# A change to a kernel

A Trainium2 kernel in Tile. Each change is traced through the code before it is run; then its result is given, and at the end why.

## The inputs

From the reference program:

~~~python
D_MODEL = 1024
BATCH = 1
SEQ = 1024
DEPTH = 2
CHUNK = 64
N_EVEN = (DEPTH + 1) // 2
N_ODD = DEPTH // 2
EPS = 1e-6
S5_WIDTH = D_MODEL
S5_GROUP = 16
S5_GROUPS = S5_WIDTH // S5_GROUP
S5_STATE = 64
RET_HEADS = 8
RET_DK = D_MODEL // (2 * RET_HEADS)
RET_DV = D_MODEL // RET_HEADS
RET_QK = RET_HEADS * RET_DK
RET_WIDTH = RET_HEADS * RET_DV
ROPE_BASE = 10000.0
AB_IN = 2 * S5_WIDTH + 2 * RET_QK + 2 * RET_WIDTH
AB_MIX = S5_WIDTH + RET_WIDTH
CONV_WIDTH = D_MODEL
CONV_K = 31
C_IN = 3 * CONV_WIDTH
kernel_name = 'hybrid_s5_retention_conformer_conv'
_drawn_inputs = setup_inputs
def setup_inputs(seed: int = 0) -> dict:
    key = jax.random.key(seed)
    ks = jax.random.split(key, 24)
    f32 = jnp.float32
    nrm = lambda k, shape, s: jax.random.normal(k, shape, f32) * s
    G, N, H = S5_GROUPS, S5_STATE, S5_GROUP
    a_re = -0.5 + nrm(ks[4], (N_EVEN, G, N), 0.01)
    a_im = math.pi * jnp.arange(N, dtype=f32)[None, None, :] + nrm(ks[5], (N_EVEN, G, N), 0.01)
    log_dt = jax.random.uniform(ks[6], (N_EVEN, G), f32, math.log(1e-3), math.log(1e-1))
    return {
        'x': nrm(ks[0], (BATCH, SEQ, D_MODEL), 1.0),
        'norm_g': 1.0 + nrm(ks[1], (DEPTH, D_MODEL), 0.01),
        'final_g': 1.0 + nrm(ks[2], (D_MODEL,), 0.01),
        'w_in_ab': nrm(ks[3], (N_EVEN, D_MODEL, AB_IN), D_MODEL ** -0.5),
        's5_a_re': a_re,
        's5_a_im': a_im,
        's5_log_dt': log_dt,
        's5_b_re': nrm(ks[7], (N_EVEN, G, N, H), (2.0 * H) ** -0.5),
        's5_b_im': nrm(ks[8], (N_EVEN, G, N, H), (2.0 * H) ** -0.5),
        's5_c_re': nrm(ks[9], (N_EVEN, G, H, N), (2.0 * N) ** -0.5),
        's5_c_im': nrm(ks[10], (N_EVEN, G, H, N), (2.0 * N) ** -0.5),
        's5_d': nrm(ks[11], (N_EVEN, S5_WIDTH), 1.0),
        's5_glu_w': nrm(ks[12], (N_EVEN, S5_WIDTH, S5_WIDTH), S5_WIDTH ** -0.5),
        's5_glu_b': nrm(ks[13], (N_EVEN, S5_WIDTH), 0.01),
        'w_out_ab': nrm(ks[14], (N_EVEN, AB_MIX, D_MODEL), AB_MIX ** -0.5),
        'w_in_c': nrm(ks[15], (N_ODD, D_MODEL, C_IN), D_MODEL ** -0.5),
        'conv_w': nrm(ks[16], (N_ODD, CONV_K, CONV_WIDTH), CONV_K ** -0.5),
        'conv_b': nrm(ks[17], (N_ODD, CONV_WIDTH), 0.01),
        'conv_ln_g': 1.0 + nrm(ks[18], (N_ODD, CONV_WIDTH), 0.01),
        'conv_ln_b': nrm(ks[19], (N_ODD, CONV_WIDTH), 0.01),
        'w_out_c': nrm(ks[20], (N_ODD, CONV_WIDTH, D_MODEL), CONV_WIDTH ** -0.5),
    }
def setup_inputs(seed=0):
    import zlib
    import numpy as np
    out = dict(_drawn_inputs(seed))
    spreads = {}
    factors = {'norm_g': 5.542,
     'final_g': 30.85,
     's5_a_re': 64.0,
     's5_a_im': 50.504,
     's5_log_dt': 51.168,
     's5_b_re': 64.0,
     's5_b_im': 64.0,
     's5_c_re': 64.0,
     's5_c_im': 64.0,
     's5_glu_b': 8.0,
     'conv_b': 8.0,
     'conv_ln_g': 49.534,
     'conv_ln_b': 47.93}
    for name, (base, spread) in spreads.items():
        noise = np.random.default_rng([zlib.crc32(name.encode()), seed]).standard_normal(out[name].shape)
        drawn = base * np.exp(spread * noise) if base else spread * noise
        out[name] = __import__('jax').numpy.asarray(drawn.astype(out[name].dtype))
    for name, factor in factors.items():
        out[name] = (out[name] * factor).astype(out[name].dtype)
    return out
~~~

## The kernel

This version passes the check below. Parts that the changes do not touch are left out, as marked.

~~~python
import math
from contextlib import ExitStack
import numpy as np
import concourse.bass as bass
import concourse.tile as tile
from concourse import mybir
from concourse.masks import make_identity
F32 = mybir.dt.float32
F32R = mybir.dt.float32r
I32 = mybir.dt.int32
AF = mybir.ActivationFunctionType
ALU = mybir.AluOpType
PSUM = bass.MemoryType.PSUM
DRAM = bass.MemoryType.DRAM
P = 128
D = 1024
T = 1024
KB = 8
HALF = 512
NH = 8
EPS = 1e-6
CONV_K = 31
MAGIC = 12582912.0
V_NG0, V_NG1, V_FG, V_GLUB, V_CB, V_LNG, V_LNB = range(7)
class Trunk:
    def __init__(self, ctx, tc, A, out, dbg=None):
        self.ctx, self.tc, self.nc, self.A, self.out = ctx, tc, tc.nc, A, out
        self.dbg = dbg or {}
    def pool(self, name, bufs=1, space=None, stack=None):
        kw = {"space": space} if space is not None else {}
        return (stack or self.ctx).enter_context(self.tc.tile_pool(name=name, bufs=bufs, **kw))
    def bank(self, name, aux=True):
        p = self.ps_aux if aux else self.ps_mm
        return p.tile([P, HALF], F32, name=name, tag="aux" if aux else "mm")
    def vec(self, which, kb):
        return self.vecs[:, which * KB + kb: which * KB + kb + 1]
    def plan(self):
        A = self.A
        seq = [(A["w_ab"][nb], f"u{nb}") for nb in range(8)]
        seq += [(A["w_ab"][nb], f"g{nb}") for nb in range(8, 24)]
        for p in range(4):
            seq += [(A["w_ab"][28 + p], f"k{p}"), (A["w_ab"][24 + p], f"q{p}")]
            seq += [(A["w_v"][2 * p + i], f"v{p}_{i}") for i in range(2)]
        seq += [(A["w_glu"][nb], f"glu{nb}") for nb in range(8)]
        def wo(h):
            return [q for nb in range(8) for q in ((A["w_out"][nb], f"wos{nb}_{h}"),
                                                   (A["w_out"][8 + nb], f"wor{nb}_{h}"))]
        def ab(h):
            return [q for nb in range(8) for q in ((A["w_c"][8 + nb], f"cb{nb}_{h}"),
                                                   (A["w_c"][nb], f"ca{nb}_{h}"))]
        seq += wo(0) + ab(0) + wo(1) + ab(1)
        seq += [(A["w_c"][16 + nb], f"cg{nb}_{h}") for h in range(2) for nb in range(8)]
        seq += [(A["w_out_c"][nb], f"woc{nb}_{h}") for h in range(2) for nb in range(8)]
        self.wseq, self.wissued, self.wgot = seq, {}, 0
    def wnext(self, name, ahead=2):
        assert self.wseq[self.wgot][1] == name, (self.wseq[self.wgot][1], name)
        for i in range(self.wgot, min(self.wgot + ahead + 1, len(self.wseq))):
            if i not in self.wissued:
                self.wissued[i] = self.wload(*self.wseq[i])
        self.wgot += 1
        return self.wissued.pop(self.wgot - 1)
    def wload(self, src, name):
        nc = self.nc
        wf = self.wp.tile([P, D], F32, name=f"wf_{name}", tag="wf", bufs=3)
        nc.sync.dma_start(wf[:], src.rearrange("p k n -> p (k n)"))
        wh = self.wp.tile([P, KB, P], F32R, name=f"wh_{name}", tag="wh", bufs=3)
        wl = self.wp.tile([P, KB, P], F32R, name=f"wl_{name}", tag="wl", bufs=3)
        fl = "p k n -> p (k n)"
        nc.scalar.copy(wh[:].rearrange(fl), wf[:])
        nc.gpsimd.tensor_tensor(wl[:].rearrange(fl), wf[:], wh[:].rearrange(fl).bitcast(F32),
                                op=ALU.subtract)
        return wh, wl
    def mm3(self, ps, w, kb, x, start, stop):
        nc = self.nc
        wh, wl = w
        xh, xl = x
        nc.tensor.matmul(ps, wh[:, kb, :], xh, start=start, stop=False)
        nc.tensor.matmul(ps, wh[:, kb, :], xl, start=False, stop=False)
        nc.tensor.matmul(ps, wl[:, kb, :], xh, start=False, stop=stop)
    def gemm(self, ps, w, xs):
        for kb in range(KB):
            self.mm3(ps, w, kb, (xs[kb][0][:], xs[kb][1][:]), kb == 0, kb == KB - 1)
    def op_tile(self, pool, tag, name):
        return pool.tile([P, HALF], F32R, name=name, tag=tag)
    def run(self):
        tc, nc, A = self.tc, self.nc, self.A
        self.ps_mm = self.pool("ps_mm", 3, PSUM)
        self.cp = self.pool("cp")
        self.wp = self.pool("wp")
        self.opA = self.pool("opA", 16)
        self.dram = self.pool("dram", 1, DRAM)
        self.vecs = self.cp.tile([P, 7 * KB], F32, name="vecs")
        nc.sync.dma_start(self.vecs[:], A["vecs"])
        self.ident = self.cp.tile([P, P], F32, name="ident")
        make_identity(nc, self.ident)
        self.ones = self.cp.tile([P, P], F32, name="ones")
        nc.vector.memset(self.ones[:], 1.0)
        self.epst = self.cp.tile([P, 1], F32, name="epst")
        nc.vector.memset(self.epst[:], EPS)
        dt = lambda n, shape: self.dram.tile(shape, F32, name=n)
# ... lines 101 to 117 left out
    def layer0_front(self, st):
        tc, nc, A = self.tc, self.nc, self.A
# ... lines 120 to 122 left out
        ev = self.pool("ev", 1, stack=early)
# ... lines 124 to 127 left out
        acc = ev.tile([P, T], F32, name="sqacc")
        for kb in range(KB):
            xt = ev.tile([P, T], F32, name=f"x_{kb}", tag="xin", bufs=2)
            nc.sync.dma_start(xt[:], A["xT"][kb])
            g = self.vec(V_NG0, kb)
            sq = acc if kb == 0 else ev.tile([P, T], F32, name=f"sq_{kb}", tag="sq", bufs=2)
# ... lines 134 to 146 left out
        self.R = self.mid.tile([P, T], F32, name="R0")
        for h in range(2):
            c = slice(h * HALF, (h + 1) * HALF)
            self.rstd(self.R[:, c], [acc[:, c]], ev, f"r0_{h}")
        rt = self.bank("rt_ps")
        for b in range(8):
            nc.tensor.matmul(rt[:, b:b + 1], acc[:, b * P:(b + 1) * P], self.ones[:, 0:1],
                             start=True, stop=True)
        self.Rtok = self.cp.tile([P, 8], F32, name="Rtok")
        rs = ev.tile([P, 8], F32, name="rts")
        nc.scalar.activation(rs[:], rt[:, :8], AF.Sqrt, scale=1.0 / D, bias=self.epst[:])
        nc.vector.reciprocal(self.Rtok[:], rs[:])
        self.s5_params(sp, ev)
        early.close()
        self.s5 = self.pool("s5w", 1, stack=st)
        def scaled(nb, w, name, cb):
            for h in range(2):
                ps = self.bank(f"mm_{name}_{h}", aux=False)
                self.gemm(ps[:], w, xs[h])
                cb(h, ps)
        def u_block(nb, w):
            ut = uv.tile([P, 8, P], F32, name=f"ut_{nb}", tag="ut", bufs=2)
            def evac(h, ps):
                r = self.R[:, h * HALF:(h + 1) * HALF]
                nc.vector.tensor_tensor(ut[:, :, h * 64:(h + 1) * 64],
                                        ps[:].rearrange("p (m j) -> p j m", j=8),
                                        r.rearrange("p (m j) -> p j m", j=8), op=ALU.mult)
            scaled(nb, w, f"u{nb}", evac)
            nc.sync.dma_start(self.u_d[nb * P:(nb + 1) * P], ut[:])
        def gate_block(nb, w, dst):
            gt = uv.tile([P, T], F32, name=f"gt_{nb}", tag="ut", bufs=2)
            def evac(h, ps):
                c = slice(h * HALF, (h + 1) * HALF)
                nc.vector.tensor_tensor(gt[:, c], ps[:], self.R[:, c], op=ALU.mult)
                nc.scalar.activation(gt[:, c], gt[:, c], AF.Silu)
            scaled(nb, w, f"g{nb}", evac)
            k = nb % 8
            nc.sync.dma_start(dst[k * P:(k + 1) * P], gt[:])
        for nb in range(8):
            u_block(nb, self.wnext(f"u{nb}"))
        for nb in range(8, 24):
            if nb % 2 == 0:
                self.s5_batch((nb - 8) // 2)
            gate_block(nb, self.wnext(f"g{nb}"), self.gs_d if nb < 16 else self.gr_d)
    def rstd(self, dst, parts, pool, name, eps=True):
        nc = self.nc
        ps = self.bank(f"{name}_ps")
        n = len(parts)
        for i, a in enumerate(parts):
            nc.tensor.matmul(ps[:], self.ones[:], a, start=i == 0, stop=i == n - 1)
        s = pool.tile([P, HALF], F32, name=f"{name}_s", tag="rstd_s", bufs=1)
        nc.scalar.activation(s[:], ps[:], AF.Sqrt, scale=1.0 / D, bias=self.epst[:])
        nc.vector.reciprocal(dst, s[:])
    def s5_params(self, sp, tp):
        nc, A = self.nc, self.A
        v = nc.vector
        n_ = [0]
        NP = 32
        def t(shape=(NP,), dt=F32, keep=None):
            n_[0] += 1
            if keep:
                return sp.tile([P, *shape], dt, name=keep)
            return tp.tile([P, *shape], dt, name=f"s5t{n_[0]}", tag=f"s5t_{'x'.join(map(str, shape))}_{dt}",
                           bufs=8)
        def ts(o, a, s1, op0, s2=None, op1=None):
            if s2 is None:
                v.tensor_scalar(o[:], a, s1, None, op0=op0)
            else:
                v.tensor_scalar(o[:], a, s1, s2, op0=op0, op1=op1)
            return o
        def tt(o, a, b, op, eng=v):
            eng.tensor_tensor(o, a, b, op=op)
        def load(name, shape, pool=sp):
            q = pool.tile([P, *shape], F32, name=f"s5_{name}")
            nc.sync.dma_start(q[:], A[name])
            return q
        prm = load("s5_prm", (3, NP))
        are, aim, ldt = prm[:, 0, :], prm[:, 1, :], prm[:, 2, :]
        br, bi = load("s5_br", (NP, 16), tp), load("s5_bi", (NP, 16), tp)
        self.cr, self.nci = load("s5_cr", (NP, 16)), load("s5_ci", (NP, 16))
        self.cbr, self.cbni = load("s5_cbr", (NP, 32)), load("s5_cbi", (NP, 32))
        self.shm = load("s5_shift", (8, P))
        self.m01 = load("s5_m01", (P,))
        v.tensor_scalar(self.nci[:], self.nci[:], -1.0, None, op0=ALU.mult)
        v.tensor_scalar(self.cbni[:], self.cbni[:], -1.0, None, op0=ALU.mult)
        def expf(x_ap, keep=None):
            x = t()
            ts(x, x_ap, -87.33, ALU.max, 88.37, ALU.min)
# ... lines 235 to 252 left out
        live = t()
# ... lines 254 to 277 left out
        cq = t((2, NP))
        ts(cq, aq[:], -1.0, ALU.mult, 1.0, ALU.add)
        ts(aq, aq[:], -1.0, ALU.mult, 2.0, ALU.add)
        sq = t((2, NP))
# ... lines 282 to 302 left out
        def cmul(orr, oi, ar, ai, brr, bii, shape, eng=v):
            t1, t2, t3, t4 = t(shape), t(shape), t(shape), t(shape)
            tt(t1[:], ar, brr, ALU.mult, eng)
            tt(t2[:], ai, bii, ALU.mult, eng)
            tt(t3[:], ar, bii, ALU.mult, eng)
            tt(t4[:], ai, brr, ALU.mult, eng)
            tt(orr, t1[:], t2[:], ALU.subtract, eng)
            tt(oi, t3[:], t4[:], ALU.add, eng)
# ... lines 311 to 351 left out
        x1 = [tp.tile([P, NP, 16], F32, name=f"s5bb{i}", tag="s5bb", bufs=4) for i in range(4)]
        gp = nc.gpsimd
# ... lines 354 to 366 left out
        def grow(er, ei, top):
            n = 1
            while n < top:
                m = min(n, top - n)
                b2 = lambda q: q[:, n, :].unsqueeze(1).broadcast_to([P, m, NP])
                cmul(er[:, n + 1:n + m + 1, :], ei[:, n + 1:n + m + 1, :], er[:, 1:m + 1, :],
                     ei[:, 1:m + 1, :], b2(er), b2(ei), (m, NP))
                n += m
# ... lines 375 to 378 left out
        self.e1 = (e1r, e1i)
        self.e2 = (e2r, e2i)
    def s5_batch(self, B):
        nc, w = self.nc, self.s5
        gp, v = nc.gpsimd, nc.vector
        q0 = 4 * B
        qs = slice(q0, q0 + 4)
        def big(name, tag, bufs, dt=F32):
            return w.tile([P, 4, P], dt, name=f"{name}_{B}", tag=tag, bufs=bufs)
        def outer(o_r, o_i, ar, ai, br, bi, view, eng, sub_i=False):
            tg = "tmpP" if eng is gp else "tmpV"
            f = lambda t: view(t[:])
            t1, t2 = big("t1" + tg, tg, 4), big("t2" + tg, tg, 4)
            eng.tensor_tensor(f(t1), ar, br, op=ALU.mult)
            eng.tensor_tensor(f(t2), ai, bi, op=ALU.mult)
            eng.tensor_tensor(o_r[:], t1[:], t2[:], op=ALU.subtract)
            t3, t4 = big("t3" + tg, tg, 4), big("t4" + tg, tg, 4)
            eng.tensor_tensor(f(t3), ar, bi, op=ALU.mult)
            eng.tensor_tensor(f(t4), ai, br, op=ALU.mult)
            eng.tensor_tensor(o_i[:], t3[:], t4[:], op=ALU.add)
        U = w.tile([P, 8, P], F32, name=f"U_{B}", tag="U", bufs=2)
# ... lines 400 to 430 left out
        V = []
# ... lines 432 to 457 left out
        gp.tensor_tensor(c1(t1), c0(zz[0]), c0(Tc), op=ALU.mult)
        gp.tensor_tensor(c1(t2), c0(zz[1]), c0(Ts), op=ALU.mult)
        t3, t4 = big("d3", "tmpP", 4), big("d4", "tmpP", 4)
        gp.tensor_tensor(c1(t3), c0(zz[0]), c0(Ts), op=ALU.mult)
        gp.tensor_tensor(c1(t4), c0(zz[1]), c0(Tc), op=ALU.mult)
# ... lines 463 to 471 left out
        Kt = w.tile([P, P], F32, name=f"Kt_{B}", tag="Kt", bufs=1)
        dd = w.tile([P, P], F32, name=f"dd_{B}", tag="dd", bufs=2)
        nc.sync.dma_start(dd[:], self.A["s5_dd"][:, B, :])
        v.tensor_tensor(Kt[:], kp[:, :P], dd[:], op=ALU.add)
        W1 = w.tile([P, P, 8], F32, name=f"W1_{B}", tag="W1", bufs=1)
# ... lines 477 to 482 left out
        yb = w.tile([P, 4, 2, P], F32, name=f"yb_{B}", tag="yb", bufs=1)
# ... lines 484 to 496 left out
    def y_pass(self, rp, cb):
        nc = self.nc
        rows = slice(cb * P, (cb + 1) * P)
        yt = rp.tile([P, 8, P], F32, name=f"yp_{cb}", tag="yp", bufs=1)
        nc.sync.dma_start(yt[:], self.y_d[rows])
        yn = rp.tile([P, P, 8], F32, name=f"yn_{cb}", tag="ynt", bufs=1)
# ... lines 503 to 505 left out
        gt = rp.tile([P, T], F32, name=f"gsl_{cb}", tag="gsl", bufs=1)
# ... lines 507 to 509 left out
    def retention(self, st):
        nc, A = self.nc, self.A
        rp = self.pool("ret", 1, stack=st)
        self.rp = rp
        self.rk = rp.tile([P, 2, T], F32, name="ropek")
        nc.sync.dma_start(self.rk[:], A["rope_k"])
        self.mask = rp.tile([P, NH, P], F32, name="retmask")
        nc.sync.dma_start(self.mask[:], A["ret_mask"])
        self.kdec = rp.tile([P, NH, 64], F32, name="kdec")
        nc.sync.dma_start(self.kdec[:], A["ret_kdec"])
        self.g128 = rp.tile([P, 4], F32, name="g128")
# ... lines 521 to 527 left out
    def ret_proj(self, pair):
        nc, A, rp = self.nc, self.A, self.rp
        rq = rp.tile([P, 2, T], F32, name=f"ropeq_{pair}", tag="ropeq", bufs=1)
        nc.sync.dma_start(rq[:], A["rope_q"][pair])
        res = []
        for nm, nb, tab in (("k", 28 + pair, self.rk), ("q", 24 + pair, rq)):
            w = self.wnext(f"{nm}{pair}")
            raw = rp.tile([P, T], F32, name=f"{nm}raw_{pair}", tag="raw", bufs=2)
            swp = rp.tile([P, T], F32, name=f"{nm}swp_{pair}", tag="swp", bufs=1)
            o = rp.tile([P, T], F32, name=f"{nm}rot_{pair}", tag=f"{nm}rot", bufs=1)
# ... lines 538 to 552 left out
        vt = rp.tile([P, 8, 256], F32, name=f"v_{pair}", tag="v", bufs=2)
# ... lines 554 to 566 left out
    def ret_heads(self, pair, K, Q, V):
        nc, rp = self.nc, self.rp
        v = nc.vector
        kt = rp.tile([P, 8, P], F32, name=f"kt_{pair}", tag="kt", bufs=1)
# ... lines 571 to 578 left out
        S = rp.tile([P, 8, P], F32, name=f"S_{pair}", tag="S", bufs=1)
# ... lines 580 to 599 left out
        sc = [rp.tile([P, 8, P], F32, name=f"sc{hh}_{pair}", tag=f"sc{hh}", bufs=1) for hh in range(2)]
# ... lines 601 to 610 left out
        for hh in range(2):
            h = 2 * pair + hh
            r = slice(64 * hh, 64 * hh + 64)
            gt = rp.tile([P, T], F32, name=f"grl_{h}", tag="grl", bufs=2)
            nc.sync.dma_start(gt[:], self.gr_d[h * P:(h + 1) * P])
            for hf in range(2):
# ... lines 617 to 623 left out
                st6 = rp.tile([P, 4, 6], F32, name=f"st_{h}_{hf}", tag="bst", bufs=2)
                mv = rp.tile([P, 4, 2], F32, name=f"mv_{h}_{hf}", tag="bmv", bufs=2)
# ... lines 626 to 628 left out
                sd = rp.tile([P, 4], F32, name=f"sd_{h}_{hf}", tag="bsd", bufs=2)
                nc.scalar.activation(sd[:], mv[:, :, 1], AF.Sqrt, bias=self.epst[:])
                rs = rp.tile([P, 4], F32, name=f"rs_{h}_{hf}", tag="brs", bufs=2)
                v.reciprocal(rs[:], sd[:])
                on = rp.tile([P, 4, P], F32, name=f"on_{h}_{hf}", tag="on", bufs=2)
                for b4 in range(4):
                    v.tensor_scalar(on[:, b4, :], ps[:, b4 * P:(b4 + 1) * P], mv[:, b4, 0:1], rs[:, b4:b4 + 1],
                                    op0=ALU.subtract, op1=ALU.mult)
                tp = self.bank(f"rt{hf}_{h}")
                for b4 in range(4):
                    nc.tensor.transpose(tp[:, b4 * P:(b4 + 1) * P], on[:, b4, :], self.ident[:])
                c = slice(hf * HALF, (hf + 1) * HALF)
                v.tensor_tensor(gt[:, c], tp[:], gt[:, c], op=ALU.mult)
            nc.sync.dma_start(self.yr_d[h * P:(h + 1) * P], gt[:])
    def split(self, src, hi, lo, eng):
        self.nc.scalar.copy(hi[:], src)
        eng.tensor_tensor(lo[:], src, hi[:].bitcast(F32), op=ALU.subtract)
    def layer0_back_and_layer1(self, st):
        nc, A = self.nc, self.A
        v, gp = nc.vector, nc.gpsimd
        opB = self.pool("opB", 16, stack=st)
        lp = self.pool("l1", 1, stack=st)
        self.ps_aux = self.pool("ps_aux1", 2, PSUM, stack=st)
        ps_cv = self.pool("ps_cv", 3, PSUM, stack=st)
        hs = lambda h: slice(h * HALF, (h + 1) * HALF)
        rows = lambda k: slice(k * P, (k + 1) * P)
        def load_split(src, name):
            res = [[], []]
            for kb in range(KB):
                f = self.wp.tile([P, T], F32, name=f"{name}f{kb}", tag="wf", bufs=3)
                nc.sync.dma_start(f[:], src[rows(kb)])
                for h in range(2):
                    a, b = (self.op_tile(self.opA, f"A{h}", f"{name}{q}{kb}_{h}") for q in "hl")
                    self.split(f[:, hs(h)], a, b, v)
                    res[h].append((a, b))
            return res
        ys_in = load_split(self.yn_d, "y")
        ys = [[None] * KB for _ in range(2)]
        for nb in range(8):
            w = self.wnext(f"glu{nb}")
            for h in range(2):
                yg = lp.tile([P, HALF], F32, name=f"yg{nb}_{h}", tag="ld", bufs=3)
                nc.sync.dma_start(yg[:], self.yg_d[rows(nb), hs(h)])
                ps = self.bank(f"mm_glu{nb}_{h}", aux=False)
                self.gemm(ps[:], w, ys_in[h])
                sg = lp.tile([P, HALF], F32, name=f"sg{nb}_{h}", tag="ev", bufs=3)
                nc.scalar.activation(sg[:], ps[:], AF.Sigmoid, bias=self.vec(V_GLUB, nb))
                v.tensor_tensor(sg[:], sg[:], yg[:], op=ALU.mult)
                a, b = (self.op_tile(opB, f"B{h}", f"ys{q}{nb}_{h}") for q in "hl")
                self.split(sg[:], a, b, v)
                ys[h][nb] = (a, b)
        yr = load_split(self.yr_d, "yr")
        hx = [None, None]
        def w_out(h):
            acc = lp.tile([P, HALF], F32, name=f"sa_{h}", tag="sacc", bufs=1)
            for nb in range(8):
                xt = lp.tile([P, HALF], F32, name=f"xr{nb}_{h}", tag="ld", bufs=3)
                nc.sync.dma_start(xt[:], A["xT"][nb, :, hs(h)])
                ws = self.wnext(f"wos{nb}_{h}")
                wr = self.wnext(f"wor{nb}_{h}")
                ps = self.bank(f"mm_wo{nb}_{h}", aux=False)
                seq = [(ws, ys[h], kb) for kb in range(KB)] + [(wr, yr[h], kb) for kb in range(KB)]
                if nb == 0:
                    seq.append(seq.pop(KB - 1))
                for i, (w, x, kb) in enumerate(seq):
                    self.mm3(ps[:], w, kb, (x[kb][0][:], x[kb][1][:]), i == 0, i == 2 * KB - 1)
                t = lp.tile([P, HALF], F32, name=f"x1_{nb}_{h}", tag="ev", bufs=3)
                v.tensor_tensor(t[:], ps[:], xt[:], op=ALU.add)
                nc.sync.dma_start(self.x1_d[rows(nb), hs(h)], t[:])
                if nb == 0:
                    nc.scalar.activation(acc[:], t[:], AF.Square)
                else:
                    sq = lp.tile([P, HALF], F32, name=f"x1q{nb}_{h}", tag="ev", bufs=3)
                    nc.scalar.activation(sq[:], t[:], AF.Square)
                    gp.tensor_tensor(acc[:], acc[:], sq[:], op=ALU.add)
            R = lp.tile([P, HALF], F32, name=f"R1_{h}", tag="R1", bufs=1)
            self.rstd(R[:], [acc[:]], lp, f"r1_{h}")
            res = []
            for kb in range(KB):
                t = lp.tile([P, HALF], F32, name=f"x1n{kb}_{h}", tag="ld", bufs=3)
                nc.sync.dma_start(t[:], self.x1_d[rows(kb), hs(h)])
                gp.tensor_tensor(t[:], t[:], R[:], op=ALU.mult)
                a, b = (self.op_tile(self.opA, f"A{h}", f"h1{q}{kb}_{h}") for q in "hl")
                g = self.vec(V_NG1, kb)
                nc.scalar.mul(a[:], t[:], g)
                v.scalar_tensor_tensor(b[:], t[:], g, a[:].bitcast(F32), op0=ALU.mult, op1=ALU.subtract)
                res.append((a, b))
            hx[h] = res
        PADW = CONV_K - 1
        ub = [[None] * 8 for _ in range(2)]
        tail = lp.tile([P, 8, PADW], F32, name="utail")
        def ab(h):
            for nb in range(8):
                wb = self.wnext(f"cb{nb}_{h}")
                pb = self.bank(f"mm_b{nb}_{h}", aux=False)
                self.gemm(pb[:], wb, hx[h])
                sg = lp.tile([P, HALF], F32, name=f"sb{nb}_{h}", tag="ev", bufs=3)
                nc.scalar.activation(sg[:], pb[:], AF.Sigmoid)
                wa = self.wnext(f"ca{nb}_{h}")
                pa = self.bank(f"mm_a{nb}_{h}", aux=False)
                self.gemm(pa[:], wa, hx[h])
                u = lp.tile([P, PADW + HALF], F32, name=f"u{nb}_{h}", tag="u", bufs=5)
                if h == 0:
                    gp.memset(u[:, :PADW], 0.0)
                else:
                    nc.scalar.copy(u[:, :PADW], tail[:, nb, :])
                v.tensor_tensor(u[:, PADW:], pa[:], sg[:], op=ALU.mult)
                if h == 0:
                    nc.scalar.copy(tail[:, nb, :], u[:, HALF:])
                ub[h][nb] = u
        def gates(h):
            for nb in range(8):
                wg = self.wnext(f"cg{nb}_{h}")
                pg = self.bank(f"mm_g{nb}_{h}", aux=False)
                self.gemm(pg[:], wg, hx[h])
                sg = lp.tile([P, HALF], F32, name=f"sgg{nb}_{h}", tag="ev", bufs=3)
                nc.scalar.activation(sg[:], pg[:], AF.Silu)
                nc.sync.dma_start(self.gs_d[rows(nb), hs(h)], sg[:])
        cw = lp.tile([P, 8, CONV_K], F32, name="convw")
        nc.sync.dma_start(cw[:], A["conv_w"])
        cv = [[None] * 8 for _ in range(2)]
        zs = [[None] * 8 for _ in range(2)]
        def conv(h):
            for n2 in range(0, 8, 2):
                accs, outs = [], []
                for nb in (n2, n2 + 1):
                    acc = ps_cv.tile([P, HALF], F32, name=f"cv{nb}_{h}", tag="cv")
                    nc.scalar.activation(acc[:], ub[h][nb][:, 0:HALF], AF.Identity, scale=cw[:, nb, 0:1],
                                         bias=self.vec(V_CB, nb))
                    accs.append(acc)
                    outs.append(opB.tile([P, HALF], F32, name=f"co{nb}_{h}", tag="B0"))
                for k in range(1, CONV_K):
                    for i, nb in enumerate((n2, n2 + 1)):
                        dst = outs[i] if k == CONV_K - 1 else accs[i]
                        v.scalar_tensor_tensor(dst[:], ub[h][nb][:, k:k + HALF], cw[:, nb, k:k + 1], accs[i][:],
                                               op0=ALU.mult, op1=ALU.add)
                cv[h][n2:n2 + 2] = outs
        def conv_norm(h):
            sm = lp.tile([P, HALF], F32, name=f"cs_{h}", tag="cs", bufs=1)
            gp.tensor_tensor(sm[:], cv[h][0][:], cv[h][1][:], op=ALU.add)
            for nb in range(2, 8):
                gp.tensor_tensor(sm[:], sm[:], cv[h][nb][:], op=ALU.add)
            mp = self.bank(f"cm_{h}")
            nc.tensor.matmul(mp[:], self.ones[:], sm[:], start=True, stop=True)
            mean = lp.tile([P, HALF], F32, name=f"mean_{h}", tag="cs2", bufs=1)
            nc.scalar.mul(mean[:], mp[:], 1.0 / D)
            acc = lp.tile([P, HALF], F32, name=f"cq_{h}", tag="cs", bufs=1)
            for nb in range(8):
                c = cv[h][nb]
                gp.tensor_tensor(c[:], c[:], mean[:], op=ALU.subtract)
                if nb == 0:
                    nc.scalar.activation(acc[:], c[:], AF.Square)
                else:
                    sq = lp.tile([P, HALF], F32, name=f"cvq{nb}_{h}", tag="ev", bufs=3)
                    nc.scalar.activation(sq[:], c[:], AF.Square)
                    gp.tensor_tensor(acc[:], acc[:], sq[:], op=ALU.add)
            R = lp.tile([P, HALF], F32, name=f"RL_{h}", tag="cs2", bufs=1)
            self.rstd(R[:], [acc[:]], lp, f"rl_{h}")
            for nb in range(8):
                c = cv[h][nb]
                gp.tensor_tensor(c[:], c[:], R[:], op=ALU.mult)
                nc.scalar.activation(c[:], c[:], AF.Silu, scale=self.vec(V_LNG, nb), bias=self.vec(V_LNB, nb))
                g = lp.tile([P, HALF], F32, name=f"gl{nb}_{h}", tag="ld", bufs=3)
                nc.sync.dma_start(g[:], self.gs_d[rows(nb), hs(h)])
                gp.tensor_tensor(g[:], g[:], c[:], op=ALU.mult)
                a, b = (self.op_tile(opB, f"B{1 - h}", f"z{q}{nb}_{h}") for q in "hl")
                self.split(g[:], a, b, gp)
                zs[h][nb] = (a, b)
        def w_out_c(h):
            acc = lp.tile([P, HALF], F32, name=f"fa_{h}", tag="sacc", bufs=1)
            x2 = []
            for nb in range(8):
                w = self.wnext(f"woc{nb}_{h}")
                xt = lp.tile([P, HALF], F32, name=f"x1l{nb}_{h}", tag="ld", bufs=3)
                nc.sync.dma_start(xt[:], self.x1_d[rows(nb), hs(h)])
                ps = self.bank(f"mm_oc{nb}_{h}", aux=False)
                self.gemm(ps[:], w, zs[h])
                t = self.opA.tile([P, HALF], F32, name=f"x2_{nb}_{h}", tag=f"A{h}")
                v.tensor_tensor(t[:], ps[:], xt[:], op=ALU.add)
                if nb == 0:
                    nc.scalar.activation(acc[:], t[:], AF.Square)
                else:
                    sq = lp.tile([P, HALF], F32, name=f"x2q{nb}_{h}", tag="ev", bufs=3)
                    nc.scalar.activation(sq[:], t[:], AF.Square)
                    gp.tensor_tensor(acc[:], acc[:], sq[:], op=ALU.add)
                x2.append(t)
            R = lp.tile([P, HALF], F32, name=f"RF_{h}", tag="R1", bufs=1)
            self.rstd(R[:], [acc[:]], lp, f"rf_{h}")
            for nb in range(8):
                t = x2[nb]
                v.scalar_tensor_tensor(t[:], t[:], self.vec(V_FG, nb), R[:], op0=ALU.mult, op1=ALU.mult)
                nc.sync.dma_start(self.out[rows(nb), hs(h)], t[:])
        w_out(0)
        ab(0)
        w_out(1)
        ab(1)
        gates(0)
        gates(1)
        conv(0)
        conv_norm(0)
        w_out_c(0)
        conv(1)
        conv_norm(1)
        w_out_c(1)
def _blocks(w):
    n = w.shape[1] // P
    return np.ascontiguousarray(w.reshape(KB, P, n, P).transpose(2, 1, 0, 3))
def _shape_constants():
    f = np.float32
    c = {}
    half = 32
    freqs = (f(10000.0) ** (-np.arange(half, dtype=f) / f(half))).astype(f)
    ang = (np.arange(T, dtype=f)[None, :] * freqs[:, None]).astype(f).astype(np.float64)
    cos, sin = np.cos(ang), np.sin(ang)
    rope = np.stack([np.concatenate([cos, cos] * 2, 0), np.concatenate([-sin, sin] * 2, 0)], 1)
    c["rope_k"] = rope.astype(f)
    gam = 1.0 - 2.0 ** (-5.0 - np.arange(NH, dtype=np.float64))
    i = np.arange(P, dtype=np.float64)
    qd = 0.125 * gam[:, None] ** ((np.arange(T) % P)[None, :] + 1.0)
    qdec = np.repeat(qd.reshape(4, 2, 1, T), 64, axis=2).reshape(4, P, 1, T)
    c["rope_q"] = (rope[None] * qdec).astype(f)
    jj, ii = np.meshgrid(i, i, indexing="ij")
    ok = ~((ii < 64) & (jj >= 64))
    m = np.where(ok[:, None, :], gam[None, :, None] ** (np.abs(ii - jj) - (ii + 1.0))[:, None, :], 0.0)
    c["ret_mask"] = m.astype(f)
    c["ret_kdec"] = np.repeat((gam[None, :] ** (127.0 - i)[:, None])[:, :, None], 64, axis=2).astype(f)
    c["ret_g128"] = np.repeat((gam ** 128.0).reshape(4, 2).T, 64, axis=0).astype(f)
    sh = np.zeros((16, 8, 8, 16, 8), f)
# ... lines 857 to 860 left out
    c["s5_shift"] = sh.reshape(P, 8, P)
    m01 = np.ones((P, P), f)
    m01[:, 0] = 0.0
    c["s5_m01"] = m01
    return {k: np.ascontiguousarray(v) for k, v in c.items()}
def layout(inp):
    inp = {k: np.asarray(v) for k, v in inp.items()}
    f = np.float32
    A = {}
    A["xT"] = inp["x"][0].T.reshape(KB, P, T)
    w = inp["w_in_ab"][0]
    order = np.concatenate([w[:, 0:2048], w[:, 4096:5120], w[:, 2048:3072]], axis=1)
    A["w_ab"] = _blocks(order)
    wv = w[:, 3072:4096].reshape(2, 4, P, 4, 256)
    A["w_v"] = wv.transpose(3, 0, 2, 1, 4).reshape(8, P, KB, P)
    A["w_glu"] = _blocks(inp["s5_glu_w"][0])
    wo = inp["w_out_ab"][0]
    A["w_out"] = np.concatenate([_blocks(wo[:1024]), _blocks(wo[1024:])], 0)
    A["w_c"] = _blocks(inp["w_in_c"][0])
# ... lines 880 to 904 left out
    return {k: np.ascontiguousarray(v, dtype=f) for k, v in A.items()}
def body(tc, A, out, dbg=None):
    with ExitStack() as ctx:
        Trunk(ctx, tc, A, out, dbg).run()
def kernel(**inputs):
    import concourse.bacc as bacc
    from concourse.bass_utils import run_bass_kernel_spmd
    arrays = layout(inputs)
    nc = bacc.Bacc("TRN2", target_bir_lowering=False, num_devices=1)
    A = {k: nc.dram_tensor(k, v.shape, F32, kind="ExternalInput").ap() for k, v in arrays.items()}
    out = nc.dram_tensor("outT", (D, T), F32, kind="ExternalOutput").ap()
    with tile.TileContext(nc) as tc:
        body(tc, A, out)
    r = run_bass_kernel_spmd(nc, [arrays], core_ids=[0])
    return np.ascontiguousarray(r.results[0]["outT"].T)[None]
~~~

## The check

Each version is built for the chip and then run in the instruction-level simulator with its race detector on. The run must end, and the outputs must be finite and agree with the reference within bounds. A version can fail by a data race, a semaphore race, a deadlock, NaN or inf, wrong values, a read of memory that it has not written, or a refusal by the build. The simulator fills memory that was never written with NaN and refuses most reads of bytes that still belong to an earlier tile. Tile gives a tile its slot at its first write; tiles of one tag take their slots in the order in which the code first writes them, while other ready work may be reordered; a deadlock over slots is found when the kernel is built.

## Change 1, to the kernel above

~~~diff
--- before.py
+++ after.py
@@ -1,5 +1,5 @@
 import math
-from contextlib import ExitStack
+from contextlib import ExitStack, contextmanager
 import numpy as np
 import concourse.bass as bass
 import concourse.tile as tile
@@ -23,6 +23,7 @@
 MAGIC = 12582912.0
 V_NG0, V_NG1, V_FG, V_GLUB, V_CB, V_LNG, V_LNB = range(7)
 class Trunk:
+    TAPS = 4
     def __init__(self, ctx, tc, A, out, dbg=None):
         self.ctx, self.tc, self.nc, self.A, self.out = ctx, tc, tc.nc, A, out
         self.dbg = dbg or {}
@@ -48,8 +49,10 @@
         def ab(h):
             return [q for nb in range(8) for q in ((A["w_c"][8 + nb], f"cb{nb}_{h}"),
                                                    (A["w_c"][nb], f"ca{nb}_{h}"))]
-        seq += wo(0) + ab(0) + wo(1) + ab(1)
-        seq += [(A["w_c"][16 + nb], f"cg{nb}_{h}") for h in range(2) for nb in range(8)]
+        def cg(h, nbs):
+            return [(A["w_c"][16 + nb], f"cg{nb}_{h}") for nb in nbs]
+        seq += wo(0) + wo(1)[:2] + ab(0) + wo(1)[2:] + cg(0, range(2)) + ab(1) + cg(0, range(2, 8))
+        seq += cg(1, range(8))
         seq += [(A["w_out_c"][nb], f"woc{nb}_{h}") for h in range(2) for nb in range(8)]
         self.wseq, self.wissued, self.wgot = seq, {}, 0
     def wnext(self, name, ahead=2):
@@ -188,13 +191,33 @@
             if nb % 2 == 0:
                 self.s5_batch((nb - 8) // 2)
             gate_block(nb, self.wnext(f"g{nb}"), self.gs_d if nb < 16 else self.gr_d)
+    def square_sum(self, pool, t, nb, h, key, accs):
+        nc = self.nc
+        sq = pool.tile([P, HALF], F32, name=f"{key}q{nb}_{h}", tag="sacc" if nb == 0 else "ev",
+                       bufs=1 if nb == 0 else 3)
+        nc.scalar.activation(sq[:], t[:], AF.Square)
+        if nb == 0:
+            accs[(key, h)] = [sq[:]]
+        elif nb < KB - 1:
+            a = accs[(key, h)][0]
+            nc.gpsimd.tensor_tensor(a, a, sq[:], op=ALU.add)
+        else:
+            accs[(key, h)].append(sq[:])
+    def at(self, priority):
+        @contextmanager
+        def cm():
+            old = self.tc.cur_priority
+            self.tc.cur_priority = priority
+            yield
+            self.tc.cur_priority = old
+        return cm()
     def rstd(self, dst, parts, pool, name, eps=True):
         nc = self.nc
         ps = self.bank(f"{name}_ps")
         n = len(parts)
         for i, a in enumerate(parts):
             nc.tensor.matmul(ps[:], self.ones[:], a, start=i == 0, stop=i == n - 1)
-        s = pool.tile([P, HALF], F32, name=f"{name}_s", tag="rstd_s", bufs=1)
+        s = pool.tile([P, HALF], F32, name=f"{name}_s", tag="ev", bufs=3)
         nc.scalar.activation(s[:], ps[:], AF.Sqrt, scale=1.0 / D, bias=self.epst[:])
         nc.vector.reciprocal(dst, s[:])
     def s5_params(self, sp, tp):
@@ -667,7 +690,7 @@
         for nb in range(8):
             w = self.wnext(f"glu{nb}")
             for h in range(2):
-                yg = lp.tile([P, HALF], F32, name=f"yg{nb}_{h}", tag="ld", bufs=3)
+                yg = lp.tile([P, HALF], F32, name=f"yg{nb}_{h}", tag="ld", bufs=2)
                 nc.sync.dma_start(yg[:], self.yg_d[rows(nb), hs(h)])
                 ps = self.bank(f"mm_glu{nb}_{h}", aux=False)
                 self.gemm(ps[:], w, ys_in[h])
@@ -679,10 +702,10 @@
                 ys[h][nb] = (a, b)
         yr = load_split(self.yr_d, "yr")
         hx = [None, None]
-        def w_out(h):
-            acc = lp.tile([P, HALF], F32, name=f"sa_{h}", tag="sacc", bufs=1)
-            for nb in range(8):
-                xt = lp.tile([P, HALF], F32, name=f"xr{nb}_{h}", tag="ld", bufs=3)
+        accs = {}
+        def w_out(h, nbs):
+            for nb in nbs:
+                xt = lp.tile([P, HALF], F32, name=f"xr{nb}_{h}", tag="ld", bufs=2)
                 nc.sync.dma_start(xt[:], A["xT"][nb, :, hs(h)])
                 ws = self.wnext(f"wos{nb}_{h}")
                 wr = self.wnext(f"wor{nb}_{h}")
@@ -695,19 +718,15 @@
                 t = lp.tile([P, HALF], F32, name=f"x1_{nb}_{h}", tag="ev", bufs=3)
                 v.tensor_tensor(t[:], ps[:], xt[:], op=ALU.add)
                 nc.sync.dma_start(self.x1_d[rows(nb), hs(h)], t[:])
-                if nb == 0:
-                    nc.scalar.activation(acc[:], t[:], AF.Square)
-                else:
-                    sq = lp.tile([P, HALF], F32, name=f"x1q{nb}_{h}", tag="ev", bufs=3)
-                    nc.scalar.activation(sq[:], t[:], AF.Square)
-                    gp.tensor_tensor(acc[:], acc[:], sq[:], op=ALU.add)
+                self.square_sum(lp, t, nb, h, "s1", accs)
+        def h1(h):
             R = lp.tile([P, HALF], F32, name=f"R1_{h}", tag="R1", bufs=1)
-            self.rstd(R[:], [acc[:]], lp, f"r1_{h}")
+            self.rstd(R[:], accs[("s1", h)], lp, f"r1_{h}")
             res = []
             for kb in range(KB):
-                t = lp.tile([P, HALF], F32, name=f"x1n{kb}_{h}", tag="ld", bufs=3)
+                t = lp.tile([P, HALF], F32, name=f"x1n{kb}_{h}", tag="ld", bufs=2)
                 nc.sync.dma_start(t[:], self.x1_d[rows(kb), hs(h)])
-                gp.tensor_tensor(t[:], t[:], R[:], op=ALU.mult)
+                (gp if kb % 2 else v).tensor_tensor(t[:], t[:], R[:], op=ALU.mult)
                 a, b = (self.op_tile(self.opA, f"A{h}", f"h1{q}{kb}_{h}") for q in "hl")
                 g = self.vec(V_NG1, kb)
                 nc.scalar.mul(a[:], t[:], g)
@@ -736,8 +755,8 @@
                 if h == 0:
                     nc.scalar.copy(tail[:, nb, :], u[:, HALF:])
                 ub[h][nb] = u
-        def gates(h):
-            for nb in range(8):
+        def gates(h, nbs):
+            for nb in nbs:
                 wg = self.wnext(f"cg{nb}_{h}")
                 pg = self.bank(f"mm_g{nb}_{h}", aux=False)
                 self.gemm(pg[:], wg, hx[h])
@@ -748,88 +767,139 @@
         nc.sync.dma_start(cw[:], A["conv_w"])
         cv = [[None] * 8 for _ in range(2)]
         zs = [[None] * 8 for _ in range(2)]
-        def conv(h):
-            for n2 in range(0, 8, 2):
-                accs, outs = [], []
-                for nb in (n2, n2 + 1):
-                    acc = ps_cv.tile([P, HALF], F32, name=f"cv{nb}_{h}", tag="cv")
-                    nc.scalar.activation(acc[:], ub[h][nb][:, 0:HALF], AF.Identity, scale=cw[:, nb, 0:1],
-                                         bias=self.vec(V_CB, nb))
-                    accs.append(acc)
-                    outs.append(opB.tile([P, HALF], F32, name=f"co{nb}_{h}", tag="B0"))
-                for k in range(1, CONV_K):
-                    for i, nb in enumerate((n2, n2 + 1)):
-                        dst = outs[i] if k == CONV_K - 1 else accs[i]
-                        v.scalar_tensor_tensor(dst[:], ub[h][nb][:, k:k + HALF], cw[:, nb, k:k + 1], accs[i][:],
-                                               op0=ALU.mult, op1=ALU.add)
-                cv[h][n2:n2 + 2] = outs
-        def conv_norm(h):
+        NT = self.TAPS
+        pilot = [None, None]
+        def conv(h, n2):
+            accs_, outs, us, first = [], [], [], []
+            for nb in (n2, n2 + 1):
+                u = ub[h][nb]
+                s0 = lp.tile([P, HALF], F32, name=f"tp{nb}_{h}_0", tag="tp", bufs=3)
+                nc.scalar.activation(s0[:], u[:, 0:HALF], AF.Identity, scale=cw[:, nb, 0:1],
+                                     bias=self.vec(V_CB, nb))
+                for k in range(1, NT):
+                    sk = lp.tile([P, HALF], F32, name=f"tp{nb}_{h}_{k}", tag="tp", bufs=3)
+                    nc.scalar.mul(sk[:], u[:, k:k + HALF], cw[:, nb, k:k + 1])
+                    gp.tensor_tensor(s0[:], s0[:], sk[:], op=ALU.add)
+                first.append(s0)
+                us.append(u)
+                accs_.append(ps_cv.tile([P, HALF], F32, name=f"cv{nb}_{h}", tag="cv"))
+                outs.append(opB.tile([P, HALF], F32, name=f"co{nb}_{h}", tag="B0"))
+            for k in range(NT, CONV_K):
+                for i, nb in enumerate((n2, n2 + 1)):
+                    src = first[i] if k == NT else accs_[i]
+                    dst = outs[i] if k == CONV_K - 1 else accs_[i]
+                    if k == CONV_K - 1 and n2 == 6:
+                        v.tensor_tensor(accs_[i][:], accs_[i][:], pilot[h][:], op=ALU.subtract)
+                    v.scalar_tensor_tensor(dst[:], us[i][:, k:k + HALF], cw[:, nb, k:k + 1], src[:],
+                                           op0=ALU.mult, op1=ALU.add)
+            cv[h][n2:n2 + 2] = outs
+        def conv_pilot(h):
             sm = lp.tile([P, HALF], F32, name=f"cs_{h}", tag="cs", bufs=1)
             gp.tensor_tensor(sm[:], cv[h][0][:], cv[h][1][:], op=ALU.add)
-            for nb in range(2, 8):
+            for nb in range(2, 6):
                 gp.tensor_tensor(sm[:], sm[:], cv[h][nb][:], op=ALU.add)
             mp = self.bank(f"cm_{h}")
             nc.tensor.matmul(mp[:], self.ones[:], sm[:], start=True, stop=True)
-            mean = lp.tile([P, HALF], F32, name=f"mean_{h}", tag="cs2", bufs=1)
-            nc.scalar.mul(mean[:], mp[:], 1.0 / D)
-            acc = lp.tile([P, HALF], F32, name=f"cq_{h}", tag="cs", bufs=1)
-            for nb in range(8):
+            pl = lp.tile([P, HALF], F32, name=f"pilot_{h}", tag="pilot", bufs=1)
+            nc.scalar.mul(pl[:], mp[:], 1.0 / (6 * P))
+            pilot[h] = pl
+        def conv_center(h):
+            acc = lp.tile([P, HALF], F32, name=f"cq_{h}", tag="cq", bufs=1)
+            for nb in range(6):
                 c = cv[h][nb]
-                gp.tensor_tensor(c[:], c[:], mean[:], op=ALU.subtract)
+                gp.tensor_tensor(c[:], c[:], pilot[h][:], op=ALU.subtract)
                 if nb == 0:
                     nc.scalar.activation(acc[:], c[:], AF.Square)
                 else:
                     sq = lp.tile([P, HALF], F32, name=f"cvq{nb}_{h}", tag="ev", bufs=3)
                     nc.scalar.activation(sq[:], c[:], AF.Square)
                     gp.tensor_tensor(acc[:], acc[:], sq[:], op=ALU.add)
-            R = lp.tile([P, HALF], F32, name=f"RL_{h}", tag="cs2", bufs=1)
-            self.rstd(R[:], [acc[:]], lp, f"rl_{h}")
+            accs[("cq", h)] = acc
+        def conv_norm(h):
+            c6, c7 = cv[h][6], cv[h][7]
+            p1 = self.bank(f"cd_{h}")
+            p2 = self.bank(f"cv2_{h}")
+            nc.tensor.matmul(p2[:], self.ones[:], accs[("cq", h)][:], start=True, stop=False)
+            sqs = []
+            for c in (c6, c7):
+                sq = lp.tile([P, HALF], F32, name=f"cvr_{h}_{len(sqs)}", tag="ev", bufs=3)
+                nc.scalar.activation(sq[:], c[:], AF.Square)
+                sqs.append(sq)
+            for i in range(2):
+                nc.tensor.matmul(p1[:], self.ones[:], (c6, c7)[i][:], start=i == 0, stop=i == 1)
+                nc.tensor.matmul(p2[:], self.ones[:], sqs[i][:], start=False, stop=i == 1)
+            dl = lp.tile([P, HALF], F32, name=f"dl_{h}", tag="cs", bufs=1)
+            nc.scalar.mul(dl[:], p1[:], 1.0 / D)
+            vr = lp.tile([P, HALF], F32, name=f"vr_{h}", tag="pilot", bufs=1)
+            nc.scalar.activation(vr[:], p1[:], AF.Square, scale=1.0 / D)
+            v.scalar_tensor_tensor(vr[:], p2[:], 1.0 / D, vr[:], op0=ALU.mult, op1=ALU.subtract)
+            nc.scalar.activation(vr[:], vr[:], AF.Sqrt, bias=self.epst[:])
+            R = lp.tile([P, HALF], F32, name=f"RL_{h}", tag="cq", bufs=1)
+            v.reciprocal(R[:], vr[:])
+            v.tensor_tensor(dl[:], dl[:], R[:], op=ALU.mult)
+            e1, e2, e3, e4 = (gp, gp, gp, gp) if h == 0 else (v, gp, gp, v)
             for nb in range(8):
                 c = cv[h][nb]
-                gp.tensor_tensor(c[:], c[:], R[:], op=ALU.mult)
+                if h == 1 and nb == 0:
+                    e2 = e3 = v
+                elif h == 1:
+                    e2 = e3 = gp
+                e1.tensor_tensor(c[:], c[:], R[:], op=ALU.mult)
+                e2.tensor_tensor(c[:], c[:], dl[:], op=ALU.subtract)
                 nc.scalar.activation(c[:], c[:], AF.Silu, scale=self.vec(V_LNG, nb), bias=self.vec(V_LNB, nb))
-                g = lp.tile([P, HALF], F32, name=f"gl{nb}_{h}", tag="ld", bufs=3)
+                g = lp.tile([P, HALF], F32, name=f"gl{nb}_{h}", tag="ld", bufs=2)
                 nc.sync.dma_start(g[:], self.gs_d[rows(nb), hs(h)])
-                gp.tensor_tensor(g[:], g[:], c[:], op=ALU.mult)
+                e3.tensor_tensor(c[:], g[:], c[:], op=ALU.mult)
                 a, b = (self.op_tile(opB, f"B{1 - h}", f"z{q}{nb}_{h}") for q in "hl")
-                self.split(g[:], a, b, gp)
+                self.split(c[:], a, b, e4)
                 zs[h][nb] = (a, b)
         def w_out_c(h):
-            acc = lp.tile([P, HALF], F32, name=f"fa_{h}", tag="sacc", bufs=1)
             x2 = []
             for nb in range(8):
                 w = self.wnext(f"woc{nb}_{h}")
-                xt = lp.tile([P, HALF], F32, name=f"x1l{nb}_{h}", tag="ld", bufs=3)
+                xt = lp.tile([P, HALF], F32, name=f"x1l{nb}_{h}", tag="ld", bufs=2)
                 nc.sync.dma_start(xt[:], self.x1_d[rows(nb), hs(h)])
                 ps = self.bank(f"mm_oc{nb}_{h}", aux=False)
                 self.gemm(ps[:], w, zs[h])
                 t = self.opA.tile([P, HALF], F32, name=f"x2_{nb}_{h}", tag=f"A{h}")
                 v.tensor_tensor(t[:], ps[:], xt[:], op=ALU.add)
-                if nb == 0:
-                    nc.scalar.activation(acc[:], t[:], AF.Square)
-                else:
-                    sq = lp.tile([P, HALF], F32, name=f"x2q{nb}_{h}", tag="ev", bufs=3)
-                    nc.scalar.activation(sq[:], t[:], AF.Square)
-                    gp.tensor_tensor(acc[:], acc[:], sq[:], op=ALU.add)
+                self.square_sum(lp, t, nb, h, "s2", accs)
+                nc.scalar.mul(t[:], t[:], self.vec(V_FG, nb))
                 x2.append(t)
             R = lp.tile([P, HALF], F32, name=f"RF_{h}", tag="R1", bufs=1)
-            self.rstd(R[:], [acc[:]], lp, f"rf_{h}")
+            self.rstd(R[:], accs[("s2", h)], lp, f"rf_{h}")
             for nb in range(8):
                 t = x2[nb]
-                v.scalar_tensor_tensor(t[:], t[:], self.vec(V_FG, nb), R[:], op0=ALU.mult, op1=ALU.mult)
+                (gp if nb % 3 == 2 else v).tensor_tensor(t[:], t[:], R[:], op=ALU.mult)
                 nc.sync.dma_start(self.out[rows(nb), hs(h)], t[:])
-        w_out(0)
-        ab(0)
-        w_out(1)
-        ab(1)
-        gates(0)
-        gates(1)
-        conv(0)
-        conv_norm(0)
-        w_out_c(0)
-        conv(1)
-        conv_norm(1)
-        w_out_c(1)
+        with self.at(100000):
+            w_out(0, range(8))
+            h1(0)
+        with self.at(200000):
+            w_out(1, range(1))
+            with self.at(110000):
+                ab(0)
+            w_out(1, range(1, 8))
+            h1(1)
+        with self.at(300000):
+            gates(0, range(2))
+            with self.at(210000):
+                ab(1)
+            gates(0, range(2, 8))
+            gates(1, range(8))
+        for h in range(2):
+            for n2 in range(0, 8, 2):
+                with self.at(800000 + 10000 * h + 1000 * n2):
+                    if n2 == 6:
+                        with self.at(150000 + h):
+                            conv_pilot(h)
+                    conv(h, n2)
+            with self.at(160000 + h):
+                conv_center(h)
+            with self.at(170000 + h):
+                conv_norm(h)
+            with self.at(400000 + 10000 * h):
+                w_out_c(h)
 def _blocks(w):
     n = w.shape[1] // P
     return np.ascontiguousarray(w.reshape(KB, P, n, P).transpose(2, 1, 0, 3))
~~~

### Trace

1. Hunks in order.
- The import adds `contextmanager`; `TAPS = 4`.
- `plan`: weight order becomes wo(0), wo(1)[:2], ab(0), wo(1)[2:], cg(0,0..1), ab(1), cg(0,2..7), cg(1).
- New `square_sum` (tags "sacc" bufs 1, "ev" bufs 3) and `at` (sets `cur_priority`).
- `rstd`: `s` moves from tag "rstd_s" bufs 1 to "ev" bufs 3.
- Tag "ld" goes from 3 to 2 slots at every use.
- `w_out` takes `nbs`; `h1` is split off; the multiply by `R` alternates gp and v.
- `gates` takes `nbs`.
- `conv`: taps 0..3 in SBUF tag "tp" bufs 3; taps 4..30 on VectorE through PSUM tag "cv"; `pilot` subtracted for n2 == 6.
- New `conv_pilot`, `conv_center` and `conv_norm`, with tags "cs", "pilot", "cq" and two aux banks `p1`, `p2`.
- `w_out_c`: final gain applied before `R`.
- New call order under priorities.

2. Weight order against `wnext`'s assert. The calls are w_out(0), w_out(1,[0]) (wos0_1, wor0_1), ab(0), w_out(1,1..7), gates(0,0..1), ab(1), gates(0,2..7), gates(1), then woc for h=0 and h=1. This matches `plan` item for item.

3. `square_sum`. Trip nb=0 writes the "sacc" tile, nb=1..6 add into it, and nb=7 appends its "ev" tile. `rstd` sums both parts with start on i=0 and stop on i=1. The "sacc" order is s1q0_0, s1q0_1, s2q0_0, s2q0_1, and each is last read in a `rstd` traced before the next is written. Inside `rstd`, `s` takes an "ev" slot while only the nb=7 `sq` and `t` precede it, and its matmul frees `sq` without needing `s`. In `w_out_c` the Square reads `t` before `nc.scalar.mul(t[:], t[:], ...)` overwrites it, a dependency Tile tracks, so the sum is of unscaled values.

4. Tag "tp", 3 slots. For n2=0: s0(0) takes slot 1, and sk 1..3 rotate through the other two, each freed by its gp add. s0(0) stays live until k=4. s0(1) takes a second slot and its sk rotate through the third. Does a fourth become necessary? s0(0) is read by the k=4 instruction for i=0, which needs only s0(0), `u` and a "cv" bank, so it can always free. At most three are live, and no wait closes on itself.

5. Tag "u", 5 slots, 16 tiles. u5_0 needs u0_0 released by conv(0,0), traced much later. That layout is unchanged, but its conditions are rechecked: conv(0,0) needs cw, "tp", "cv" and a "B0" slot. The 16 "B0" slots hold ys[0], whose last readers are in w_out(0), traced before ab(0). conv(0,0) and conv(0,2) can therefore run and free u0..u3, and conv(0,4) follows once u5_0 is written.

6. New coupling: conv(h,6) reads `pilot[h]` at k=30. `conv_pilot(h)` is called before `conv(h, 6)`, so the name is bound. What must be written first?
- `sm` needs "cs" and cv[h][0..5].
- `mp` needs an "aux" bank. Earlier aux tiles in code order are r1_0_ps and r1_1_ps. Tiles of one tag are first written in code order, so `cm_0` follows r1_1_ps, which needs w_out(1,1..7).
- w_out(1,1..7) needs mm banks and weights after ab(0). ab(0) ends with u7_0, which needs u0..u2 freed, and that is reachable by step 5.

So pilot_0 is reachable without ab(1), and u6_0, u7_0 free afterwards. Before that, u0_1..u2_1 fit in the three other slots. After it u3_1 and u4_1 fit.

7. Does ab(1) finish? u5_1 needs u0_1 released, which is conv(1,0). That call writes:
- "tp" and "cv" after conv(0,6), which is reachable.
- `co0_1`, `co1_1` in tag "B0". "B0" has 16 slots; co0..7_0 hold 8, and z for h=0 goes to "B1". co0..7_1 take the other 8.

conv(1,0) through conv(1,4) have no tag shared with conv_norm(0) or w_out_c(0), so they can run early and free u0_1..u5_1. u5_1, u6_1, u7_1 need only u0_1..u2_1, so ab(1) completes, then the gates. conv_norm(0) loads `gs_d` from gates(0), then w_out_c(0) runs. conv_pilot(1) waits on "cs" held by dl_0, freed at the end of conv_norm(0). conv(1,6) waits on that with nothing behind it needing u6_1 or u7_1.

8. conv_center and conv_norm tags for h=0. The "ev" tiles cvq1..5_0 follow sgg7_1 in code order, so they wait for gates(1), reachable by step 7. Does anything needed by ab(1) wait on them? co*_1 use free slots, so no. `vr` (tag "pilot") needs pilot_0 released; its readers are conv(0,6) and conv_center(0), both earlier. `R` (tag "cq") needs `acc` released by the first `p2` matmul. `dl` (tag "cs") needs `sm` released by `mp`. `p1` and `p2` take both aux banks, after `cm_0` is freed by `pl`. In code `p2` is written before `p1`, with both slots free. For h=1, z tiles go to "B0": 16 tiles, with 8 slots free after co*_0. Each trip frees co nb_1 after its split. Free count before trip nb is 8 − nb, so trip 6 has 2 and leaves 1. Trip 7 needs 2: zh7_1 takes the last slot, and zl7_1 needs the seventeenth while co7_1 is live.

9. Checking that count. Before trip 7, z tiles for nb=0..6 hold 14 slots and are live until w_out_c(1), whose `gemm` at every nb reads all of zs[1], including zl7_1. co7_1 holds 1, making 15. `self.split(c[:], a, b, e4)` writes `a` (slot 16), then `eng.tensor_tensor(lo[:], src, hi...)` writes `b` while reading `src`, which is now `c` itself. co7_1 releases only after that instruction, which needs a slot. Could a z tile free instead? Its last reader is the gemm for nb=7 of w_out_c(1). The earlier gemms need zl7_1 at kb=7, matmuls complete in program order according to the Trainium skill ("TensorE: Matmul & The Clock Gate"), and with 3 mm banks nb=7 cannot start before nb=0 finishes. The base split `g[:]`, a tile of tag "ld": `c` was last read by `gp.tensor_tensor(g[:], g[:], c[:], ...)`, so the peak was 16. The change raises it to 17 on every schedule.

10. Values. Blocks 0..5 are centred on their own mean, so their total is zero, and the residual mean is sum(c6+c7)/D, which `p1` gives. `vr` = E[c²] − δ², and c·R − δ·R is the normalised value. The statistics agree with the base. Taps 0..3 plus 4..30 cover all 31.

11. Operand legality. `v.tensor_tensor(accs_[i], accs_[i], pilot)` and the `vr` instruction each have one PSUM input. GpSimd touches only SBUF tiles.

12. Space and the earlier `rstd` call. In `lp`, "tp" adds 6 KiB, "pilot" and "cq" add 4; "ld", "rstd_s" and "cs2" drop 6: net +4 KiB per partition. The total cannot be formed. Pool `ev` in layer0_front grows by 4 KiB for tag "ev"; lines of that function and of `run` are left out.

13. Weighing. A space refusal cannot be shown from the printed lines. The "B0" shortage in conv_norm(1) at nb=7 is certain: zl7_1 waits for a slot that only its own write, or matmuls dependent on it, can free. The forecast is a deadlock over slots, found at build.

Verdict before the run: it deadlocks (chance of passing: 4 in 100).

### Result

The version deadlocked.

~~~text
DeadlockException: Deadlock detected!
Tile wh_woc3_1_10497 (needed by I-10499, InstTensorCopy from kernel.py::72) is waiting for a slot of tag 'wh' of pool 'wp' (bufs=3); all of that tag's slots are held by wh_woc0_1_9904, wh_woc1_1_9943, wh_woc2_1_10459.
Tile wf_woc6_1_10612 (needed by I-10613, InstDMACopy from kernel.py::68) is waiting for a slot of tag 'wf' of pool 'wp' (bufs=3); all of that tag's slots are held by wf_woc3_1_10495, wf_woc4_1_10534, wf_woc5_1_10573.
Tile x1l2_1_10540 (needed by I-10541, InstDMACopy from kernel.py::861) is waiting for a slot of tag 'ld' of pool 'l1' (bufs=2); all of that tag's slots are held by x1l0_1_10463, x1l1_1_10501.
Tile zl7_1_10454 (needed by I-10456, InstTensorTensor from kernel.py::668) is waiting for a slot of tag 'B0' of pool 'opB' (bufs=16); all of that tag's slots are held by co7_1_10277, zh0_1_10383, zh1_1_10393, zh2_1_10403, zh3_1_10413, zh4_1_10423, zh5_1_10433, zh6_1_10443, zh7_1_10453, zl0_1_10384, zl1_1_10394, zl2_1_10404, zl3_1_10414, zl4_1_10424, zl5_1_10434, zl6_1_10444.
If the tiles on a line above must be live at the same time, raise bufs= for their tag or give some of them another tag.
  line 986, in kernel: with tile.TileContext(nc) as tc:
~~~

## Trying a fix

Step 9 found this fault: `zl7_1` is refused a "B0" slot while `co7_1`, `zh0_1` to `zh7_1` and `zl0_1` to `zl6_1` hold all 16. The "wh", "wf" and "ld" lines, with `woc` weights and `x1l0_1`, `x1l1_1`, are its consequences.

~~~diff
--- before.py
+++ after.py
@@ -850,7 +850,7 @@
                 g = lp.tile([P, HALF], F32, name=f"gl{nb}_{h}", tag="ld", bufs=2)
                 nc.sync.dma_start(g[:], self.gs_d[rows(nb), hs(h)])
-                e3.tensor_tensor(c[:], g[:], c[:], op=ALU.mult)
+                e3.tensor_tensor(g[:], g[:], c[:], op=ALU.mult)
                 a, b = (self.op_tile(opB, f"B{1 - h}", f"z{q}{nb}_{h}") for q in "hl")
-                self.split(c[:], a, b, e4)
+                self.split(g[:], a, b, e4)
                 zs[h][nb] = (a, b)
         def w_out_c(h):
~~~

The product lands in the "ld" tile, so `co7_1` is last read by the multiply. At nb=7 the "B0" tiles needed are then 14 + 2 = 16. No space is added. The risk is "ld" with 2 slots: each `gl` tile now lives until its split, but the splits need only slots already free by then. A second fault hidden by the deadlock, such as a value or race error, is the remaining doubt. Chance of passing: 88 in 100.

The patched version passed the check.

The run confirms that releasing `co7_1` at the multiply clears the slot deadlock, and the forecast's doubt about a hidden fault is settled for this check; the patched version was not run on a chip. The patch cures the fault. It gives up the change's product in place, so each `gl` tile again holds an "ld" slot until its split. Raising `bufs` of `opB` to 17 is another place, at 2 KiB more per partition for each of its two tags; it was not run, and the printed lines do not show whether that space is free.

## Why change 1 failed

A tile keeps its slot until its last reader finishes, so an output of the same tag as a tile that the instruction reads needs a slot of its own. The rule comes from the code and the message. Before the change `gp.tensor_tensor(g[:], g[:], c[:], op=ALU.mult)` was the last reader of `c`, and the split read `g`, of tag "ld": each `co` slot was free before `lo` was written.

On a chip. The build stops while the instructions are being ordered, so no program exists and nothing reaches a chip.

The trace in hindsight. Step 9 decided it, with the count that step 8 began.

Step 12 is right in "net +4 KiB": "tp" +6, "pilot" and "cq" +4, "ld" −2, "rstd_s" −2, "cs2" −2 does give +4 in `lp`, but "Pool `ev` in layer0_front grows by 4 KiB" holds only if no "ev" tag exists in the left-out lines, so it rested on them.

The patched version keeps the same SBUF tags and slot counts, and it passed, which settles the open space doubt. Its build bears out the slot chains of steps 4 to 7, and its simulator run the values of step 10.

To carry over. When a change makes an instruction read a tile whose tag its newly written output tile shares, recount the live tiles of that tag where most are live, here the last loop trip, with input and output both live, against `bufs`.
